# A change to a kernel

A Trainium2 kernel in Tile. Each change is traced through the code before it is run; then its result is given, and at the end why.

## The inputs

From the reference program:

~~~python
D_MODEL = 1024
BATCH = 1
SEQ = 2048
DEPTH = 1
CONV_WIDTH = D_MODEL // 2
CONV_K = 3
RWKV_WIDTH = D_MODEL - CONV_WIDTH
HEAD_SIZE = 64
RWKV_HEADS = RWKV_WIDTH // HEAD_SIZE
D_DECAY_LORA = 64
D_AAA_LORA = 64
D_GATE_LORA = 128
D_FF = -(-8 * D_MODEL // (3 * 256)) * 256
N_MOD = 6
DEEPNORM_ALPHA = (2.0 * DEPTH) ** 0.25
DEEPNORM_BETA = (8.0 * DEPTH) ** -0.25
LN_EPS = 1e-5
GN_EPS = 64e-5
N_CONV_COLS = 3 * CONV_WIDTH
N_SHIFT_COLS = 3 * RWKV_WIDTH + D_DECAY_LORA + D_AAA_LORA + D_GATE_LORA
N_IN_COLS = N_CONV_COLS + N_SHIFT_COLS
kernel_name = "hymba_conv_rwkv7_deepnorm_adaln"
_drawn_inputs = setup_inputs
def setup_inputs(seed: int = 0) -> dict:
    key = jax.random.key(seed)
    ks = jax.random.split(key, 24)
    def nrm(k, shape, scale):
        return jax.random.normal(k, shape, jnp.float32) * scale
    L, D = DEPTH, D_MODEL
    return {
        "x": nrm(ks[0], (BATCH, SEQ, D), 1.0),
        "c": nrm(ks[1], (BATCH, D), 1.0),
        "w_mod": nrm(ks[2], (L, D, N_MOD * D), 0.1 * D ** -0.5),
        "b_mod": nrm(ks[3], (L, N_MOD * D), 0.02),
        "w_in": nrm(ks[4], (L, D, N_IN_COLS), D ** -0.5),
        "conv_w": nrm(ks[5], (L, CONV_K, CONV_WIDTH), CONV_K ** -0.5),
        "mu_shift": jax.random.uniform(ks[6], (L, N_SHIFT_COLS), jnp.float32),
        "w0": jax.random.uniform(ks[7], (L, RWKV_WIDTH), jnp.float32, -5.0, -1.0),
        "w_decay_up": nrm(ks[8], (L, D_DECAY_LORA, RWKV_WIDTH), 0.1 * D_DECAY_LORA ** -0.5),
        "a0": nrm(ks[9], (L, RWKV_WIDTH), 0.1),
        "a_up": nrm(ks[10], (L, D_AAA_LORA, RWKV_WIDTH), 0.1 * D_AAA_LORA ** -0.5),
        "g_up": nrm(ks[11], (L, D_GATE_LORA, RWKV_WIDTH), D_GATE_LORA ** -0.5),
        "k_k": 0.85 + nrm(ks[12], (L, RWKV_WIDTH), 0.02),
        "k_a": 1.0 + nrm(ks[13], (L, RWKV_WIDTH), 0.02),
        "r_k": nrm(ks[14], (L, RWKV_HEADS, HEAD_SIZE), 0.1),
        "lnx_g": 1.0 + nrm(ks[15], (L, RWKV_WIDTH), 0.02),
        "lnx_b": nrm(ks[16], (L, RWKV_WIDTH), 0.02),
        "w_out": nrm(ks[17], (L, D, D), DEEPNORM_BETA * D ** -0.5),
        "ln1_g": 1.0 + nrm(ks[18], (L, D), 0.02),
        "ln1_b": nrm(ks[19], (L, D), 0.02),
        "w_ffn_in": nrm(ks[20], (L, D, 2 * D_FF), D ** -0.5),
        "w_ffn_out": nrm(ks[21], (L, D_FF, D), DEEPNORM_BETA * D_FF ** -0.5),
        "ln2_g": 1.0 + nrm(ks[22], (L, D), 0.02),
        "ln2_b": nrm(ks[23], (L, D), 0.02),
    }
def setup_inputs(seed=0):
    import zlib
    import numpy as np
    out = dict(_drawn_inputs(seed))
    spreads = {}
    factors = {'w_decay_up': 8.0,
     'a0': 7.069,
     'a_up': 7.212,
     'k_k': 32.986,
     'k_a': 8.0,
     'lnx_g': 23.344,
     'lnx_b': 24.348,
     'ln1_g': 2.793,
     'ln1_b': 2.72,
     'ln2_g': 7.95,
     'ln2_b': 8.219}
    for name, (base, spread) in spreads.items():
        noise = np.random.default_rng([zlib.crc32(name.encode()), seed]).standard_normal(out[name].shape)
        drawn = base * np.exp(spread * noise) if base else spread * noise
        out[name] = __import__('jax').numpy.asarray(drawn.astype(out[name].dtype))
    for name, factor in factors.items():
        out[name] = (out[name] * factor).astype(out[name].dtype)
    return out
~~~

## The kernel

This version passes the check below. Parts that the changes do not touch are left out, as marked.

~~~python
import collections
import functools
import itertools
import math
from contextlib import ExitStack
import concourse.bass as bass
import concourse.tile as tile
from concourse import mybir
from concourse._compat import with_exitstack
F32 = mybir.dt.float32
F32R = mybir.dt.float32r
AF = mybir.ActivationFunctionType
ALU = mybir.AluOpType
AX = mybir.AxisListType
PSUM = bass.MemoryType.PSUM
DRAM = bass.MemoryType.DRAM
P = 128
D = 1024
KT = D // P
S = 2048
# ... lines 21 to 24 left out
NQ = 4
QT = S // NQ
C = 64
NC_Q = QT // C
# ... lines 29 to 31 left out
MMB, RBB = 3, 2
ORDER = (
    ("u0", "u1", "c0", "c1", "u2", "u3", "c2", "c3"),
    ("u0", "u1", "c0", "c1", "u2", "u3", "c2", "c3", "f0", "o0"),
    ("u0", "u1", "c0", "c1", "u2", "u3", "c2", "c3"),
    ("u0", "u1", "c0", "u2", "u3", "c1", "c2", "c3", "o1", "o2"),
)
PE_K = (8, 2, 2, 2, 2, 2, 2, 2)
WARM = 13
AT = 8
AHEAD = 3
LAST = 4
# ... lines 44 to 50 stand in the diff
GN_EPS = 64e-5
KAPPA = 0.5 * math.exp(-0.5)
V_W0, V_A0, V_KK, V_KA, V_RK, V_LG, V_LB = 0, 4, 8, 12, 16, 20, 24
V_MU = 28
V_CW = 42
# ... lines 56 to 62 stand in the diff
        self.now, self.tasks = 0.0, []
    def spawn(self, task, lasting=False):
        self.tasks.append([self.now, None, task, lasting])
    def side(self):
# ... lines 67 to 78 left out
        more = True
        while more or any(last or not t[3] for t in self.tasks):
# ... lines 81 to 90 left out
def kernel_body(
# ... lines 92 to 106 left out
    cst: bass.AP,
# ... lines 108 to 110 left out
):
# ... lines 112 to 116 left out
    psum = ctx.enter_context(tc.tile_pool(name="psum", bufs=1, space=PSUM))
    yT = dram.tile([KT, P, S], F32, name="yT")
    h2d = dram.tile([KT, P, S], F32, name="h2d")
    xhd = dram.tile([S, D], F32, name="xhd")
    gtd = dram.tile([D], F32, name="gtd")
    fd = dram.tile([S // HT, 7, FK, P, 512], F32, name="fd")
    vecs = const.tile([P, NV], F32, name="vecs")
    load(out=vecs, in_=vec)
    cs = const.tile([P, KT], F32, name="cs")
    load(out=cs, in_=cT)
# ... lines 127 to 133 stand in the diff
    nhalf = const.tile([P, 16], F32, name="nhalf")
    dve.memset(nhalf, -0.5)
    pmod = const.tile([P, 40], F32, name="pmod")
    sh1, sc1p, gt1p, sh2, sc2 = (pmod[:, 8 * i:8 * i + 8] for i in range(5))
    s_c = const.tile([P, KT], F32, name="s_c")
    th_c = const.tile([P, KT], F32, name="th_c")
    act.activation(th_c, cs, AF.Tanh, scale=0.5)
    dve.scalar_tensor_tensor(out=s_c, in0=th_c, scalar=1.0, in1=cs, op0=ALU.add, op1=ALU.mult)
    dve.tensor_scalar(s_c, s_c, 0.5, None, ALU.mult)
    def mm_tile(name):
        return psum.tile([P, 512], F32, tag="mm", name=name, bufs=MMB)
    def mod_sums(macc):
# ... lines 146 to 150 left out
        pieces = [(j, kt, n) for j in range(4) for kt in range(KT) for n in range(2)]
        w = fetch(*pieces[0])
        for (j, kt, n), then in zip(pieces, pieces[1:] + [None]):
            acc, sk, w0 = macc[:, j, n * 512:(n + 1) * 512], s_c[:, kt:kt + 1], w
            w = then and fetch(*then)
            if kt == 0:
                act.activation(acc, w0, AF.Identity, scale=sk)
            else:
                act.activation(w0, w0, AF.Identity, scale=sk)
# ... lines 160 to 162 left out
        ps = mm_tile(f"psm{j}")
# ... lines 164 to 177 left out
        act.copy(out=hi, in_=raw)
        (lo_eng or pool).tensor_sub(lo, raw, hi)
    def mm3(ps, lh, ll, rh, rl, start, stop):
        pe.matmul(ps, lh, rh, start=start, stop=False)
        pe.matmul(ps, lh, rl, start=False, stop=False)
        pe.matmul(ps, ll, rh, start=False, stop=stop)
    wp = ctx.enter_context(tc.tile_pool(name="wp", bufs=1))
    hp_ = ctx.enter_context(tc.tile_pool(name="hp", bufs=1))
    lnp = ctx.enter_context(tc.tile_pool(name="lnp", bufs=1))
    done = set()
    s2 = const.tile([P, 8], F32, name="s2")
    b2 = const.tile([P, 8], F32, name="b2")
    def f512(tag, name, bufs, dt=F32):
# ... lines 191 to 198 left out
    def dense(mov, *tiles):
        pss = [mm_tile("d" + name) for _, name in tiles]
# ... lines 201 to 214 left out
    def norm_stats(z, u):
        st = lnp.tile([P, 2, 6], F32, tag="st", name="st" + u, bufs=5)
# ... lines 217 to 234 left out
    def out_proj(q, spawn, raws=None):
# ... lines 236 to 246 left out
        def add(n, mt):
            yield 0, 1.2
            pst = psum.tile([P, 4, P], F32, tag="rb", bufs=RBB, name=f"mtt{q}_{n}")
            for a in range(4):
                pe.transpose(pst[:, a, :], mt[:, a * P:(a + 1) * P], ident)
            xs = xz[:, :, n * P:(n + 1) * P]
            dve.scalar_tensor_tensor(out=xs, in0=xs, scalar=ALPHA, in1=pst, op0=ALU.mult, op1=ALU.add)
            yield 0.45, 0
        def norm():
# ... lines 256 to 264 left out
            for a in range(4):
                z = xz[:, a, :]
                t0 = q * QT + a * P
                for n in range(2):
                    ps = psum.tile([P, 4, P], F32, tag="rb", bufs=RBB, name=f"ht{q}_{a}_{n}")
                    for i in range(4):
                        k = 4 * n + i
                        pe.transpose(ps[:, i, :], z[:, k * P:(k + 1) * P], ident)
                    for i in range(4):
                        k = 4 * n + i
                        act.activation(hb[:, k, :], ps[:, i, :], AF.Identity, scale=s2[:, k:k + 1],
                                       bias=b2[:, k:k + 1])
# ... lines 277 to 279 left out
            done.add(("norm", q))
        for ns in ((0, 1), (2,), (3,), (4,), (5,), (6, 7)):
            pss = yield from dense(ys, *((wout[n], f"o{q}_{n}") for n in ns))
            if ns[0] == 0:
                while q and ("norm", q - 1) not in done:
                    yield None
                xz = lnp.tile([P, 4, D], F32, tag="xz", name=f"xz{q}", bufs=1)
                load(out=xz, in_=x[qs, :].rearrange("(a p) d -> p a d", p=P))
            for n, ps in zip(ns, pss):
                mt = lnp.tile([P, QT], F32, tag="mt", name=f"mt{q}_{n}", bufs=1)
                act.activation(mt, ps, AF.Identity, scale=gt1p[:, n:n + 1])
                spawn(add(n, mt))
        spawn(norm(), True)
    with ExitStack() as ph1:
        rw = ph1.enter_context(tc.tile_pool(name="rw", bufs=1))
        dsc = ph1.enter_context(tc.tile_pool(name="dsc", bufs=1, space=DRAM))
# ... lines 296 to 303 stand in the diff
        dve.tensor_scalar(nkk, vecs[:, V_KK:V_KK + 4], -1.0, None, ALU.mult)
# ... lines 305 to 310 stand in the diff
        blkr = rw.tile([P, P], F32R, name="blkr")
        carry = rw.tile([P, 2, 14], F32, name="carry")
        dve.memset(carry, 0.0)
        zcar = rw.tile([P, 4, 2], F32, name="zcar")
        dve.memset(zcar, 0.0)
# ... lines 316 to 326 stand in the diff
            pool.memset(Gfs[i], 0.0)
        def late_loads():
            load(out=kst, in_=cst)
            raw = f512("raw", "upraw", 3)
# ... lines 331 to 333 left out
            act.copy(out=blkr, in_=blk)
# ... lines 335 to 337 left out
        def t2k(tag, name, bufs=1, dt=F32):
            return rw.tile([P, QT], dt, tag=tag, name=name, bufs=bufs)
        def shifted(q, ps, i, o):
            a = t2k("A", "A", 1)
            act.activation(a, ps, AF.Identity, scale=omu[:, i:i + 1])
            m = mu[:, i:i + 1]
            dve.scalar_tensor_tensor(out=o[:, 1:QT], in0=ps[:, 0:QT - 1], scalar=m, in1=a[:, 1:QT],
                                     op0=ALU.mult, op1=ALU.add)
            dve.scalar_tensor_tensor(out=o[:, 0:1], in0=carry[:, q % 2, i:i + 1], scalar=m, in1=a[:, 0:1],
                                     op0=ALU.mult, op1=ALU.add)
            act.copy(out=carry[:, 1 - q % 2, i:i + 1], in_=ps[:, QT - 1:QT])
        def c3(ap):
            return ap.rearrange("p (c t) -> p c t", t=C)
# ... lines 351 to 359 stand in the diff
            for i, (w, t) in enumerate(((uph, th), (uph, tl), (upl, th))):
                for ps, hr in ((psz, slice(0, 64)), (psa, slice(64, 128))):
                    pe.matmul(ps, w[hr, cols], t[hr, :], start=i == 0, stop=i == 2)
            tz = t2k("tz", "tz" + u)
            act.activation(tz, psz, AF.Tanh, bias=w0h[:, hp:hp + 1], scale=0.5)
            dve.tensor_scalar(tz, tz, 1.0, None, ALU.add)
            cum = tz
            dve.tensor_tensor_scan(cum, rst, tz, 0.0, op0=ALU.mult, op1=ALU.add)
            Pi = t2k("Pi", "Pi" + u)
# ... lines 369 to 386 stand in the diff
            yield 1.0, 0, until("bt", n - 1)
# ... lines 388 to 464 stand in the diff
            for b in range(4):
                p0 = b * 32
                t0 = (b % 2) * 32
                load(out=Nd[b].rearrange("c s t -> s c t"), in_=Np[p0:p0 + 32, :, t0:t0 + 32])
            Ns = rw.tile([P, 1024], F32, tag="Ns", name="Ns" + u, bufs=1)
            load(out=Ns, in_=Nd.rearrange("b c s t -> (b c) (s t)").unsqueeze(0).to_broadcast([4, 32, 1024]))
# ... lines 471 to 477 left out
            def dots(*terms):
                vs = []
                for pr, (_, i0, i1) in zip(prs, terms):
                    shape = list(i0.shape)[1:]
                    v = pr[:, :math.prod(shape)]
                    v = v.rearrange("p (j k) -> p j k", k=shape[-1]) if len(shape) == 2 else \
                        v.rearrange("p (j t k) -> p j t k", k=shape[-1], t=shape[1])
                    dve.tensor_tensor(out=v, in0=i0, in1=i1, op=ALU.mult)
                    vs.append(v)
                for v, (o, _, _) in zip(vs, terms):
                    dve.tensor_reduce(out=o, in_=v, axis=AX.X, op=ALU.add)
            for t in range(1, 16):
                dots(*((g[:, :nj, t], g[:, :nj, :t + 1],
                        Nv[:, n0:n0 + t + 1, n0 + t].unsqueeze(1).to_broadcast([P, nj, t + 1]))
# ... lines 492 to 499 left out
            for b in range(4):
                p0 = b * 32
                t0 = (b % 2) * 32
                load(out=Gf[p0:p0 + 32, :, t0:t0 + 32], in_=Gd[b].rearrange("c j t -> j c t"))
            GT = rw.tile([P, NC_Q, 32], F32, tag="G", name="GT" + u, bufs=1)
            dve.transpose(out=GT, in_=Gf[:, :, 0:32])
            yield 0, D_PQ
            Q = rw.tile([P, NC_Q, 32], F32, tag="pr", name="Q" + u, bufs=2)
            psq = psum.tile([P, NC_Q, 32], F32, tag="sv", name="pq" + u, bufs=1)
            for c in range(NC_Q):
                for h in range(2):
                    p0 = h * 64
                    pe.matmul(psq[p0 + 32:p0 + 64, c, :], Np[p0:p0 + 32, c, 32:64], GT[p0:p0 + 32, c, :],
                              start=True, stop=True)
            for h in range(2):
                p0 = h * 64
                act.copy(out=Q[p0 + 32:p0 + 64], in_=psq[p0 + 32:p0 + 64])
            yield 1.0, 1.0
            psg = psum.tile([P, NC_Q, 32], F32, tag="sv", name="pg" + u, bufs=1)
            for c in range(NC_Q):
                for h in range(2):
                    p0 = h * 64
                    pe.matmul(psg[p0:p0 + 32, c, :], Q[p0 + 32:p0 + 64, c, :], Gf[p0 + 32:p0 + 64, c, 32:64],
                              start=True, stop=True)
            for h in range(2):
                p0 = h * 64
# ... lines 526 to 583 stand in the diff
            pool.tensor_scalar(ms, ms, -1.0 / C, None, ALU.mult)
            yc = rw.tile([P, NC_Q, C], F32, tag="yc", name="yc" + u, bufs=1)
            dve.tensor_tensor(out=yc, in0=y8, in1=ms.unsqueeze(2).to_broadcast([P, NC_Q, C]), op=ALU.add)
            ysq = rw.tile([P, NC_Q, C], F32, tag="yo", name="ysq" + u, bufs=1)
            act.activation(ysq, yc, AF.Square)
            vs = rw.tile([P, NC_Q], F32, tag="vs", name="vs" + u, bufs=2)
            dve.tensor_reduce(out=vs, in_=ysq, axis=AX.X, op=ALU.add)
            pool.tensor_scalar(vs, vs, 1.0 / C, GN_EPS, ALU.mult, ALU.add)
            pool.tensor_tensor(out=vs, in0=vs, in1=nhalf[:, 0:NC_Q], op=ALU.pow)
            pool.tensor_tensor(out=yc, in0=yc, in1=vs.unsqueeze(2).to_broadcast([P, NC_Q, C]), op=ALU.mult)
            yield 0, D_PT
            psT = psum.tile([P, 4, P], F32, tag="sv", name="pt" + u, bufs=1)
            for i in range(4):
                pe.transpose(psT[:, i, :], yc[:, 2 * i:2 * i + 2, :].rearrange("p h d -> p (h d)"), ident)
            yo = t2k("yo", "yo" + u)
            act.activation(yo, psT.rearrange("p c t -> p (c t)"), AF.Identity, scale=vecs[:, V_LG + hp:V_LG + hp + 1],
                           bias=vecs[:, V_LB + hp:V_LB + hp + 1])
            pool.tensor_tensor(out=yo, in0=yo, in1=bv, op=ALU.add)
            yield 0.43, D_G
            psG = psum.tile([P, 512], F32, tag="sv", name="g" + u, bufs=1)
            pe.matmul(psG, gu[:, cols], sg, start=True, stop=True)
            yg = t2k("yc", "yg" + u)
            dve.tensor_tensor(out=yg, in0=yo, in1=psG, op=ALU.mult)
            load(out=yT[4 + hp, :, q * QT:(q + 1) * QT], in_=yg)
            done.add(("tail", n))
            yield 0.86, 0
        def conv(q, g, hT, got):
            psc = got.pop(0) if got else (yield from dense(hT, (win[4 + g], f"{q}_{4 + g}")))[0]
            cg = t2k("cg", f"cg{q}_{g}")
            act.copy(out=cg, in_=psc)
            psu = got.pop(0) if got else (yield from dense(hT, (win[8 + g], f"{q}_{8 + g}")))[0]
            z = rw.tile([P, QT + 2], F32, tag="z", name=f"z{q}_{g}", bufs=1)
            pool.tensor_copy(z[:, 0:2], zcar[:, g, :])
            dve.tensor_tensor(out=z[:, 2:QT + 2], in0=cg, in1=psu, op=ALU.mult)
            pool.tensor_copy(zcar[:, g, :], z[:, QT:QT + 2])
            w = [vecs[:, V_CW + 4 * j + g:V_CW + 4 * j + g + 1] for j in range(3)]
            t = t2k("cg", f"zc{q}_{g}")
            act.activation(t, z[:, 0:QT], AF.Identity, scale=w[0])
            dve.scalar_tensor_tensor(out=t, in0=z[:, 1:QT + 1], scalar=w[1], in1=t, op0=ALU.mult, op1=ALU.add)
            dve.scalar_tensor_tensor(out=t, in0=z[:, 2:QT + 2], scalar=w[2], in1=t, op0=ALU.mult, op1=ALU.add)
            psb, = yield from dense(hT, (win[g], f"{q}_{g}"))
            dve.tensor_tensor(out=t, in0=t, in1=psb, op=ALU.mult)
            load(out=yT[g, :, q * QT:(q + 1) * QT], in_=t)
        class Inputs:
# ... lines 628 to 633 left out
            def make(self, k):
                q = self.q
                xr = lnp.tile([P, QT], F32, tag="xr", name=f"xr{q}_{k}", bufs=2)
                load(out=xr, in_=xT[k, :, q * QT:(q + 1) * QT])
                hh, hl = hpair(f"h{q}_{k}")
                act.activation(hh, xr, AF.Identity, scale=sc1p[:, k:k + 1], bias=sh1[:, k:k + 1])
                dve.tensor_scalar(xr, xr, sc1p[:, k:k + 1], sh1[:, k:k + 1], ALU.mult, ALU.add)
                dve.tensor_sub(hl, xr, hh)
                self.got.append((hh, hl))
        def start(hT):
            tiles = (24, 25, 12, 16, 20)
# ... lines 645 to 661 stand in the diff
            def fetch(n):
                mods.append(w_slots[2 * n:2 * n + 2])
                for j, w in enumerate(mods[n]):
                    for i in range(2):
                        load(out=w[i], in_=wmod1[1 - j, n, :, i * 512:(i + 1) * 512])
                xr = t2k(("tz", "Pi", "ta", "nb", "sq", "yo", "yc", "cg")[n], f"xr0_{n}")
                load(out=xr, in_=xT[n, :, 0:QT])
                xs.append(xr)
            def fetch_w(i, h):
                raws[i, h] = next(r_slots)
# ... lines 672 to 679 left out
            def sums(n):
                for j, kn in ((1, KT), (0, KT - PE_K[n])):
                    if kn:
                        acc = accs[n, j] = (macc[:, 0, n * P:(n + 1) * P] if j else
                                            rw.tile([P, P], F32, tag="G", name=f"acc{n}", bufs=1))
                        for kt in range(kn):
                            wk, sk = mods[n][1 - j][kt // 4][:, kt % 4 * P:(kt % 4 + 1) * P], s_c[:, kt:kt + 1]
                            if kt == 0:
                                dve.tensor_scalar(acc, wk, sk, None, ALU.mult)
                            else:
                                dve.scalar_tensor_tensor(out=acc, in0=wk, scalar=sk, in1=acc, op0=ALU.mult, op1=ALU.add)
            def operand(n):
                ps = psum.tile([P, 512], F32, tag=("sv", "ch", "y")[n % 3], name=f"psm0_{n}", bufs=1)
# ... lines 693 to 725 left out
            for k in range(KT):
# ... lines 727 to 736 left out
                for at, (n, m) in enumerate(passes):
                    if at == AT and k + 1 < KT:
# ... lines 739 to 742 left out
                    pe.matmul(pss[n], w[:, ks], r, start=k == 0 and m == 0, stop=k == KT - 1 and m == 1)
                    yield MM
            late_loads()
            return pss
        def low_rank(q, ps, ps2):
            t1 = t2k("r", f"lr{q}")
            shifted(q, ps, 12, t1)
            act.activation(t1[0:64], t1[0:64], AF.Tanh)
            th = t2k("th", f"th{q}", 1, F32R)
            tl = t2k("tl", f"tl{q}", 1, F32R)
            split(th, tl, t1, dve)
            sg = t2k("sg", f"sg{q}", 2)
            shifted(q, ps2, 13, sg)
            act.activation(sg, sg, AF.Tanh, scale=0.5)
            dve.tensor_scalar(sg, sg, 0.5, 0.5, ALU.mult, ALU.add)
            return th, tl, sg
        def rkv(q, hp, hT, lo, got):
            n = NHP * q + hp
            u = f"{q}_{hp}"
            ps = got.pop(0) if got else (yield from dense(hT, (win[12 + hp], f"{q}_{12 + hp}")))[0]
            r = t2k("r", "r" + u)
            shifted(q, ps, hp, r)
            ps = got.pop(0) if got else (yield from dense(hT, (win[16 + hp], f"{q}_{16 + hp}")))[0]
# ... lines 766 to 774 stand in the diff
                mod_cols(j, macc[:, j - 2, :])
            mod_row(macc[:, 3, :], rw)
            dve.tensor_scalar(gt1p, gt1p, 1.0, None, ALU.add)
# ... lines 778 to 783 left out
        def stream():
            for q in range(NQ):
# ... lines 786 to 788 left out
                if q == 0:
                    macc = lnp.tile([P, 4, D], F32, tag="xz", name="macc1", bufs=1)
                    sums = mod_sums(macc)
                    spawn(sums)
                todo = list(ORDER[q])
                while todo:
                    at = 0
                    while todo[at][0] == "u" and not ready(NHP * q + int(todo[at][1])):
                        at = next((j for j, x in enumerate(todo) if x[0] in "co"), None)
                        if at is None:
                            yield None
                            at = 0
                    kind, i = todo.pop(at)
# ... lines 802 to 827 left out
    def plus_minus(out, blocks, terms, eng=None):
        a, b = terms
        (eng or dve).tensor_tensor(out=out, in0=blocks[a], in1=blocks[b.lstrip("-")],
                                   op=ALU.subtract if b[0] == "-" else ALU.add)
# ... lines 832 to 840 left out
        def add(b, in0, in1, op=ALU.add):
            if (b, t) not in c:
                c[b, t] = temp(f"c{b}{u}")
            dve.tensor_tensor(out=c[b, t], in0=in0, in1=in1, op=op)
# ... lines 845 to 862 left out
    def bank(name):
        tag, bufs = next(banks)
        return psum.tile([P, 512], F32, tag=tag, name=name, bufs=bufs)
    with ExitStack() as ph2:
# ... lines 867 to 993 left out
                stats[half, b[0], t] = lnp.tile([P, 2, 6], F32, tag="st", name=f"st{half}_{b}_{t}", bufs=5)
# ... lines 995 to 1082 left out
        with tc.manual_schedule(engines={mybir.EngineType.PE}):
            for t, fs in enumerate(after(half, i)):
                ts = slice(t * P, (t + 1) * P)
                for m, (fh, fl, wh, wl) in enumerate(got3):
# ... lines 1087 to 1090 left out
def _arrays(inp):
# ... lines 1092 to 1100 left out
    assert vec.shape == (P, NV)
    f = np.float32
    pi = np.arange(P)
    cst = np.zeros((P, NK), f)
# ... lines 1105 to 1112 stand in the diff
            ginit[r * 32:(r + 1) * 32, 32 * i + 4 * r + i] = 1
    ginit[:, 128:384:17] = 1
    cst[:, K_RST:K_RST + QT] = (np.arange(QT) % C != 0)
    b_mod = inp["b_mod"][0].reshape(6, D)
    w_in = inp["w_in"][0]
    w_mod = inp["w_mod"][0].reshape(KT, P, 6, D)
    return dict(
        xT=c(inp["x"][0].T).reshape(KT, P, S),
        x=c(inp["x"][0]),
        cT=c(col(inp["c"][0])),
        wmod1=c(w_mod[:, :, :2].reshape(KT, P, 2, KT, P).transpose(2, 3, 1, 0, 4)).reshape(2, KT, P, KT * P),
        wmod2=c(w_mod[:, :, 2:].transpose(2, 0, 1, 3)),
        vec=c(vec),
        win=c(w_in.reshape(KT, P, -1, P).transpose(2, 1, 0, 3)),
        wup=c(np.concatenate([inp["w_decay_up"][0], inp["a_up"][0]], axis=0)),
        gup=c(inp["g_up"][0]),
        wout=c(inp["w_out"][0].reshape(KT, P, KT, P).transpose(2, 1, 0, 3)),
        wfi=c(inp["w_ffn_in"][0].reshape(KT, P, 2 * FT, P).transpose(2, 1, 0, 3)),
        wfo=c(inp["w_ffn_out"][0].reshape(FT, P, D)),
        rows=c(np.stack([inp["ln1_g"][0], inp["ln1_b"][0], inp["ln2_g"][0], inp["ln2_b"][0], b_mod[5]])),
        cst=cst,
        ginit=ginit,
    )
_OUTS = [((1, S, D), "float32")]
def kernel(**inputs):
# ... lines 1138 to 1144 left out
    for name, a in _arrays(inputs).items():
        arrays[f"in_{name}_dram"] = a
        args.append(nc.dram_tensor(f"in_{name}_dram", a.shape, _mybir.dt.from_np(a.dtype), kind="ExternalInput").ap())
    for i, (shape, dtype) in enumerate(_OUTS):
        dt = _mybir.dt.from_np(_np.dtype(dtype))
        args.append(nc.dram_tensor(f"out_{i}_dram", shape, dt, kind="ExternalOutput").ap())
# ... lines 1151 to 1155 left out
~~~

## The check

Each version is built for the chip and then run in the instruction-level simulator with its race detector on. The run must end, and the outputs must be finite and agree with the reference within bounds. A version can fail by a data race, a semaphore race, a deadlock, NaN or inf, wrong values, a read of memory that it has not written, or a refusal by the build. The simulator fills memory that was never written with NaN and refuses most reads of bytes that still belong to an earlier tile. Tile gives a tile its slot at its first write; tiles of one tag take their slots in the order in which the code first writes them, while other ready work may be reordered; a deadlock over slots is found when the kernel is built.

## Change 1, to the kernel above

~~~diff
--- before.py
+++ after.py
@@ -44,7 +44,7 @@
 D_M = 2.3
 D_M0 = 0.0
 D_N, D_H = 9.0, 2.7
-D_SS, D_B, D_SC, D_PQ, D_U, D_S, D_X, D_PT, D_G = 2.09, 7.34, 4.73, 36.62, 1.5, 1.81, 0.98, 12.0, 3.34
+D_SS, D_B, D_SC, D_PQ, D_EV, D_W, D_CH, D_PT, D_G = 2.09, 7.34, 4.73, 36.62, 0.7, 1.8, 1.0, 12.0, 3.34
 MM = 0.216
 ALPHA = 2.0 ** 0.25
 LN_EPS = 1e-5
@@ -56,7 +56,7 @@
 V_LN1G, V_LN1B = 54, 62
 V_BMOD = 70
 NV = 118
-K_ID, K_BLK, K_MASK, K_RST = 0, 128, 256, 512
+K_ID, K_BLK, K_STRICT, K_INCL, K_ID64, K_RST = 0, 128, 256, 320, 384, 512
 NK = 1024
 class Interleave:
     def __init__(self):
@@ -127,7 +127,8 @@
     kst = const.tile([P, NK], F32, name="kst")
     ident = kst[:, K_ID:K_ID + P]
     blk = kst[:, K_BLK:K_BLK + P]
-    mask = kst[:, K_MASK:K_MASK + 2 * P]
+    strict, incl, id64 = (kst[:, k:k + C].unsqueeze(1).to_broadcast([P, NC_Q, C])
+                          for k in (K_STRICT, K_INCL, K_ID64))
     rst = kst[:, K_RST:K_RST + QT]
     ones = const.tile([P, P], F32, name="ones")
     dve.memset(ones, 1.0)
@@ -296,8 +297,8 @@
         omu = rw.tile([P, 14], F32, name="omu")
         dve.tensor_scalar(omu, vecs[:, V_MU:V_MU + 14], -1.0, 1.0, ALU.mult, ALU.add)
         mu = vecs[:, V_MU:V_MU + 14]
-        hvec = rw.tile([P, 24], F32, name="hvec")
-        w0h, a0h, kkh, nkk, kah, omka = (hvec[:, 4 * i:4 * i + 4] for i in range(6))
+        hvec = rw.tile([P, 40], F32, name="hvec")
+        w0h, a0h, kkh, nkk, kah, omka, *halves = (hvec[:, 4 * i:4 * i + 4] for i in range(10))
         dve.tensor_scalar(w0h, vecs[:, V_W0:V_W0 + 4], 0.5, None, ALU.mult)
         dve.tensor_scalar(a0h, vecs[:, V_A0:V_A0 + 4], 0.5, None, ALU.mult)
         dve.tensor_scalar(kkh, vecs[:, V_KK:V_KK + 4], 0.5, None, ALU.mult)
@@ -305,6 +306,9 @@
         dve.tensor_scalar(kah, vecs[:, V_KA:V_KA + 4], 0.5, None, ALU.mult)
         dve.tensor_scalar(omka, vecs[:, V_KA:V_KA + 4], -0.5, 1.0, ALU.mult, ALU.add)
         k_k = vecs[:, V_KK:V_KK + 4]
+        for i, (low, high) in enumerate(((kkh, kah), (kkh, omka), (kah, kkh), (omka, kkh))):
+            dve.tensor_copy(halves[i][0:64], low[0:64])
+            dve.tensor_copy(halves[i][64:128], high[64:128])
         uph = rw.tile([P, 512], F32R, name="uph")
         upl = rw.tile([P, 512], F32R, name="upl")
         gu = rw.tile([P, 512], F32, name="gu")
@@ -316,11 +320,6 @@
         Sst = [rw.tile([P, C], F32, name=f"Sst{i}") for i in range(NHP)]
         for i in range(NHP):
             pool.memset(Sst[i], 0.0)
-        Az = rw.tile([P, NC_Q, 2, C], F32, name="Az")
-        pool.memset(Az, 0.0)
-        Rzs = [rw.tile([P, NC_Q, 2, C], F32, name=f"Rz{i}") for i in range(2)]
-        for i in range(2):
-            pool.memset(Rzs[i], 0.0)
         Gfs = [rw.tile([P, NC_Q, C], F32, name=f"Gf{i}") for i in range(2)]
         Gds = [dsc.tile([4, NC_Q, 32, 32], F32, name=f"Gd{i}") for i in range(2)]
         for i in range(2):
@@ -351,9 +350,15 @@
         def unit(n, q, hp, r, kx, vx, lo):
             u = f"{q}_{hp}"
             th, tl, sg = lo
+            heads = tuple(slice(h * 64, h * 64 + 64) for h in range(2))
             def until(what, i):
                 return lambda: i < 0 or (what, i) in done
-            v = vx[:, 0:QT]
+            def each(f):
+                for c in range(NC_Q):
+                    for h in range(2):
+                        f(c, h, heads[h], heads[1 - h])
+            def rb(name, shape=(NC_Q, C)):
+                return psum.tile([P, *shape], F32, tag="rb", bufs=RBB, name=name + u)
             cols = slice(hp * P, (hp + 1) * P)
             psz = mm_tile("z" + u)
             psa = psum.tile([P, 512], F32, tag="rb", bufs=RBB, name="a" + u)
@@ -369,18 +374,17 @@
             act.activation(Pi, cum, AF.Exp, scale=KAPPA)
             ta = t2k("ta", "ta" + u)
             act.activation(ta, psa, AF.Tanh, bias=a0h[:, hp:hp + 1], scale=0.5)
-            nb = t2k("nb", "nb" + u)
-            dve.tensor_scalar(nb, ta, kkh[:, hp:hp + 1], kkh[:, hp:hp + 1], ALU.mult, ALU.add)
+            x1, x2 = t2k("nb", "x1" + u), t2k("x2", "x2" + u)
+            for x, (m, o) in ((x1, halves[0:2]), (x2, halves[2:4])):
+                dve.tensor_scalar(x, ta, m[:, hp:hp + 1], o[:, hp:hp + 1], ALU.mult, ALU.add)
             mk = ta
-            dve.tensor_scalar(mk, ta, kah[:, hp:hp + 1], omka[:, hp:hp + 1], ALU.mult, ALU.add)
+            act.activation(mk, ta, AF.Identity, scale=kah[:, hp:hp + 1], bias=omka[:, hp:hp + 1])
             sq = t2k("sq", "sq" + u)
             act.activation(sq, kx, AF.Square, scale=k_k[:, hp:hp + 1])
             yield 1.3, D_SS
             pss = psum.tile([P, NC_Q], F32, tag="rb", bufs=RBB, name="ss" + u)
-            for c in range(NC_Q):
-                for h in range(2):
-                    hr = slice(h * 64, h * 64 + 64)
-                    pe.matmul(pss[hr, c:c + 1], sq[hr, c * C:(c + 1) * C], ones[hr, 0:1], start=True, stop=True)
+            each(lambda c, h, hr, kr: pe.matmul(pss[hr, c:c + 1], sq[hr, c * C:(c + 1) * C], ones[hr, 0:1],
+                                                start=True, stop=True))
             rn2 = rw.tile([P, NC_Q], F32, tag="rn2", name="rn2" + u, bufs=3)
             dve.tensor_scalar(rn2, pss, 1e-24, None, ALU.max)
             dve.reciprocal(rn2, rn2)
@@ -388,77 +392,74 @@
             kP = Pi
             dve.tensor_tensor(out=kP, in0=Pi, in1=kx, op=ALU.mult)
             BK = rw.tile([P, NC_Q, 2 * C], F32, tag="BK", name="BK" + u, bufs=1)
-            for h, eng in ((0, dve), (1, pool)):
-                hr = slice(h * 64, h * 64 + 64)
-                b0 = C * h
-                k0 = C - b0
-                eng.tensor_tensor(out=BK[hr, :, b0:b0 + C], in0=c3(kP[hr]), in1=c3(nb[hr]), op=ALU.mult)
-                eng.tensor_tensor(out=BK[hr, :, k0:k0 + C], in0=c3(kP[hr]), in1=c3(mk[hr]), op=ALU.mult)
+            dve.tensor_tensor(out=BK[:, :, 0:C], in0=c3(kP), in1=c3(x1), op=ALU.mult)
+            pool.tensor_tensor(out=BK[:, :, C:2 * C], in0=c3(kP), in1=c3(x2), op=ALU.mult)
             rk = t2k("sq", "rk" + u)
             pool.tensor_tensor(out=rk, in0=kx, in1=mk, op=ALU.mult)
             dve.scalar_tensor_tensor(out=rk, in0=rk, scalar=vecs[:, V_RK + hp:V_RK + hp + 1], in1=r,
                                      op0=ALU.mult, op1=ALU.mult)
             rkh, rkl = (t2k(tag, f"rk{x}{u}", 1, F32R) for x, tag in (("h", "nb"), ("l", "Pi")))
             split(rkh, rkl, rk, dve)
-            yield 0, D_B, until("chain", n - 2)
+            yield 0, D_B, until("y", n - 2)
             Pc = rw.tile([P, NC_Q, C + 1], F32, tag="Pc", name="Pc" + u, bufs=2)
             pool.memset(Pc[:, :, 0:1], 1.0)
             act.activation(Pc[:, :, 1:C + 1], c3(cum), AF.Exp, scale=-KAPPA)
-            Rz = Rzs[hp % 2]
-            for h in range(2):
-                hr = slice(h * 64, h * 64 + 64)
-                dve.scalar_tensor_tensor(out=Az[hr, :, h, :], in0=c3(kx[hr]), scalar=nkk[hr, hp:hp + 1],
-                                         in1=Pc[hr, :, 0:C], op0=ALU.mult, op1=ALU.mult)
-                pool.tensor_tensor(out=Rz[hr, :, h, :], in0=c3(r[hr]), in1=Pc[hr, :, 1:C + 1], op=ALU.mult)
-            VS = rw.tile([P, 2, NC_Q + 1, C], F32, tag="VS", name="VS" + u, bufs=2)
-            for c4 in range(NC_Q // 4):
-                ps = psum.tile([P, 4, P], F32, tag="rb", bufs=RBB, name=f"pv{u}_{c4}")
-                for ci in range(4):
-                    c = 4 * c4 + ci
-                    pe.transpose(ps[:, ci, :], vx[:, c * C:c * C + P], ident)
-                act.copy(out=VS[64:128, 0, 4 * c4 + 1:4 * c4 + 5], in_=ps[64:128, :, 0:C])
-                act.copy(out=VS[0:64, 1, 4 * c4:4 * c4 + 4], in_=ps[0:64, :, C:2 * C])
+            Ak = rw.tile([P, NC_Q, C], F32, tag="Ak", name="Ak" + u, bufs=1)
+            dve.scalar_tensor_tensor(out=Ak, in0=c3(kx), scalar=nkk[:, hp:hp + 1], in1=Pc[:, :, 0:C],
+                                     op0=ALU.mult, op1=ALU.mult)
+            R = rw.tile([P, NC_Q, C], F32, tag="R", name="R" + u, bufs=2)
+            pool.tensor_tensor(out=R, in0=c3(r), in1=Pc[:, :, 1:C + 1], op=ALU.mult)
+            VU = rw.tile([P, NC_Q, 2, C], F32, tag="VU", name="VU" + u, bufs=2)
+            ps = rb("v")
+            each(lambda c, h, hr, kr: pe.matmul(ps[kr, c, :], vx[hr, c * C:(c + 1) * C], ident[hr, hr],
+                                                start=True, stop=True))
+            for h, kr in enumerate(reversed(heads)):
+                act.copy(out=VU[kr, :, h, :], in_=ps[kr])
             psb = mm_tile("b" + u)
             pe.matmul(psb, blkr, rkh, start=True, stop=False)
             pe.matmul(psb, blkr, rkl, start=False, stop=True)
             bv = t2k("bv", "bv" + u, 3)
-            dve.tensor_tensor(out=bv, in0=psb, in1=v, op=ALU.mult)
+            dve.tensor_tensor(out=bv, in0=psb, in1=vx, op=ALU.mult)
             done.add(("prep", n))
-            yield 1.3, D_SC
-            def slot(h, c):
-                return NC_Q if h == 0 and c == 0 else c
-            ST = rw.tile([P, NC_Q, 2, 2, C], F32, tag="ST", name="ST" + u, bufs=2)
-            for c2 in range(NC_Q // 2):
-                ps = psum.tile([P, 2, 2, 2, C], F32, tag="rb", bufs=RBB, name=f"sc{u}_{c2}")
-                for ci in range(2):
-                    c = 2 * c2 + ci
-                    for i, z in enumerate((Az, Rz)):
-                        pe.matmul(ps[:, ci, i].rearrange("p h t -> p (h t)"), BK[:, c, :],
-                                  z[:, c].rearrange("p h t -> p (h t)"), start=True, stop=True)
-                dve.tensor_tensor(
-                    out=ST[:, 2 * c2:2 * c2 + 2].rearrange("p c i h t -> p c (i h t)"),
-                    in0=ps.rearrange("p c i h t -> p c (i h t)"),
-                    in1=mask.unsqueeze(1).to_broadcast([P, 2, 2 * P]), op=ALU.mult)
-                yield 0.86, 0.4
-            BTs = []
-            for c4 in range(NC_Q // 4):
-                BT = rw.tile([P, 4, 2 * C], F32, tag="BT", name=f"BT{u}_{c4}", bufs=4)
-                BTs.append(BT)
-                ps = psum.tile([P, 4, P], F32, tag="rb", bufs=RBB, name=f"bt{u}_{c4}")
+            yield 1.5, D_SC
+            first = tuple(slice(C * h, C * h + C) for h in range(2))
+            ps = rb("sn")
+            each(lambda c, h, hr, kr: pe.matmul(ps[hr, c, :], BK[hr, c, first[h]], Ak[hr, c, :], start=True, stop=True))
+            Np = rw.tile([P, NC_Q, C], F32, tag="Np", name="Np" + u, bufs=2)
+            dve.tensor_tensor(out=Np, in0=ps, in1=rn2.unsqueeze(2).to_broadcast([P, NC_Q, C]), op=ALU.mult)
+            yield 0.9, 0
+            AV = rw.tile([P, NC_Q, 2, C], F32, tag="AV", name="AV" + u, bufs=2)
+            ps1 = rb("at")
+            each(lambda c, h, hr, kr: pe.matmul(ps1[hr, c, :], Ak[hr, c, :], ident[hr, hr], start=True, stop=True))
+            act.copy(out=AV[:, :, 0, :], in_=ps1)
+            yield 0.9, 0
+            ps2 = rb("sk")
+            each(lambda c, h, hr, kr: pe.matmul(ps2[kr, c, :], BK[hr, c, first[1 - h]], Ak[hr, c, :],
+                                                start=True, stop=True))
+            AK = rw.tile([P, NC_Q, C], F32, tag="AK", name="AK" + u, bufs=1)
+            dve.tensor_tensor(out=AK, in0=ps2, in1=strict, op=ALU.mult)
+            yield 0.9, 0
+            BT, Ym = [], []
+            for h in range(2):
+                t = rw.tile([P, 4, 2 * C], F32, tag="BT", name=f"BT{u}_{h}", bufs=4)
+                ps3 = rb(f"bt{h}", (4, P))
                 for ci in range(4):
-                    pe.transpose(ps[:, ci, :], BK[:, 4 * c4 + ci, :], ident)
-                act.copy(out=BT, in_=ps)
-                yield 0.43, 0
+                    pe.transpose(ps3[:, ci, :], BK[:, 4 * h + ci, :], ident)
+                act.copy(out=t, in_=ps3)
+                BT.append(t)
+                yield 0.45, 0
+                t = rw.tile([P, NC_Q, C], F32, tag="Ym", name=f"Ym{u}_{h}", bufs=4)
+                ps4 = rb(f"sr{h}")
+                for c in range(NC_Q):
+                    pe.matmul(ps4[:, c, :], BK[heads[h], c, :], R[heads[h], c, :], start=True, stop=True)
+                dve.tensor_tensor(out=t, in0=ps4, in1=incl, op=ALU.mult)
+                Ym.append(t)
+                yield 0.9, 0
+            ps5 = rb("x")
+            each(lambda c, h, hr, kr: pe.matmul(ps5[hr, c, :], AK[kr, c, :], VU[kr, c, h, :], start=True, stop=True))
+            act.copy(out=AV[:, :, 1, :], in_=ps5)
             done.add(("bt", n))
-            yield 0, 0, until("solve", n - 1)
-            Np = rw.tile([P, NC_Q, C], F32, tag="Np", name="Np" + u, bufs=1)
-            for h in range(2):
-                hr = slice(h * 64, h * 64 + 64)
-                dve.tensor_tensor(out=Np[hr], in0=ST[hr, :, 0, h, :],
-                                   in1=rn2[hr].unsqueeze(2).to_broadcast([64, NC_Q, C]), op=ALU.mult)
-            for h in range(2):
-                hr = slice(h * 64, h * 64 + 64)
-                act.copy(out=ST[hr, :, 0, h, :], in_=Az[hr, :, h, :])
+            yield 0.9, 0, until("solve", n - 1)
             Gf = Gfs[hp % 2]
             Nd = dsc.tile([4, NC_Q, 32, 32], F32, tag="Nd", name="Nd" + u, bufs=2)
             Gd = Gds[hp % 2]
@@ -526,58 +527,51 @@
                 act.copy(out=Gf[p0:p0 + 32, :, 32:64], in_=psg[p0:p0 + 32])
             done.add(("solve", n))
             yield 1.0, 1.0
-            for h in range(2):
-                hr = slice(h * 64, h * 64 + 64)
-                pool.tensor_copy(VS[hr, h, slot(h, 0), :], Sst[hp][hr])
-            yield 0, 0, until("chain", n - 1)
+            yield 0, 0, until("y", n - 1)
+            WT = rw.tile([P, NC_Q, C], F32, tag="WT", name="WT" + u, bufs=1)
+            for c4 in range(2):
+                cs4 = slice(4 * c4, 4 * c4 + 4)
+                ps = rb(f"w{c4}", (4, 2, C))
+                for ci in range(4):
+                    for hr in heads:
+                        pe.matmul(ps[hr, ci].rearrange("p i t -> p (i t)"), Gf[hr, 4 * c4 + ci, :],
+                                  AV[hr, 4 * c4 + ci].rearrange("p i t -> p (i t)"), start=True, stop=True)
+                rn = rn2[:, cs4].unsqueeze(2).to_broadcast([P, 4, C])
+                dve.tensor_tensor(out=WT[:, cs4, :], in0=ps[:, :, 0, :], in1=rn, op=ALU.mult)
+                for h, hr in enumerate(heads):
+                    dve.tensor_tensor(out=VU[hr, cs4, h, :], in0=ps[hr, :, 1, :], in1=rn[hr], op=ALU.mult)
+                yield 0.9, D_W if c4 else 0
+            ps = rb("m")
+            each(lambda c, h, hr, kr: pe.matmul(ps[hr, c, :], WT[hr, c, :], BT[c // 4][hr, c % 4, hr],
+                                                start=True, stop=True))
+            MT = rw.tile([P, NC_Q, C], F32, tag="MT", name="MT" + u, bufs=1)
+            dve.tensor_tensor(out=MT, in0=ps, in1=id64, op=ALU.add)
+            yield 0.9, 0
+            ps1 = rb("ry")
+            each(lambda c, h, hr, kr: pe.matmul(ps1[hr, c, :], WT[hr, c, :], Ym[h][hr, c, :], start=True, stop=True))
+            dve.tensor_tensor(out=R, in0=ps1, in1=R, op=ALU.add)
+            S = rw.tile([P, NC_Q, C], F32, tag="S", name="S" + u, bufs=1)
+            act.copy(out=S[:, 0, :], in_=Sst[hp])
+            psS = psum.tile([P, NC_Q, C], F32, tag="ch", name="s" + u, bufs=1)
+            each(lambda c, h, hr, kr: pe.matmul(psS[hr, c, :], BT[c // 4][:, c % 4, hr], VU[:, c, h, :],
+                                                start=c == 0, stop=False, skip_group_check=True))
+            yield 1.8, D_EV, until("tail", n - 1)
             psY = psum.tile([P, NC_Q // 2, 2, C], F32, tag="y", name="y" + u, bufs=1)
-            VUs = []
+            def yo(c, h):
+                return psY[c % 2 * 64:c % 2 * 64 + 64, c // 2, h, :]
             for c in range(NC_Q):
-                psX = psum.tile([P, C], F32, tag="ch", name=f"x{u}_{c}", bufs=1)
-                for h in range(2):
-                    pe.matmul(psX[h * 64:h * 64 + 64, :], ST[:, c, 0, h, :], VS[:, h, slot(h, c), :], start=True, stop=True)
-                Xs = rw.tile([P, C], F32, tag="Xs", name=f"xs{u}_{c}", bufs=2)
-                dve.tensor_copy(Xs, psX)
-                VU = rw.tile([P, 2, C], F32, tag="VU", name=f"VU{u}_{c}", bufs=4)
-                act.copy(out=VU[64:128, 0], in_=VS[64:128, 0, slot(0, c)])
-                act.copy(out=VU[0:64, 1], in_=VS[0:64, 1, c])
-                yield 0.23, D_U
-                psU = psum.tile([P, C], F32, tag="ch", name=f"u{u}_{c}", bufs=1)
-                for h in range(2):
-                    hr = slice(h * 64, h * 64 + 64)
-                    pe.matmul(psU[hr, :], Gf[hr, c, :], Xs[hr, :], start=True, stop=True)
-                dve.tensor_scalar(VU[0:64, 0], psU[0:64, :], rn2[0:64, c:c + 1], None, ALU.mult)
-                dve.tensor_scalar(VU[64:128, 1], psU[64:128, :], rn2[64:128, c:c + 1], None, ALU.mult)
-                SP = rw.tile([P, C], F32, tag="SP", name=f"sp{u}_{c}", bufs=2)
-                for h in range(2):
-                    hr = slice(h * 64, h * 64 + 64)
-                    act.activation(SP[hr, :], VS[hr, h, slot(h, c), :], AF.Identity, scale=Pc[hr, c, C:C + 1])
-                yield 0.23, D_S
-                psS = psum.tile([P, C], F32, tag="ch", name=f"s{u}_{c}", bufs=1)
-                for h in range(2):
-                    hr = slice(h * 64, h * 64 + 64)
-                    pe.matmul(psS[hr, :], BTs[c // 4][:, c % 4, hr], VU[:, h], start=True, stop=True)
-                if c < NC_Q - 1:
-                    for h in range(2):
-                        hr = slice(h * 64, h * 64 + 64)
-                        dve.scalar_tensor_tensor(out=VS[hr, h, c + 1, :], in0=psS[hr, :], scalar=Pc[hr, c, C:C + 1],
-                                                 in1=SP[hr, :], op0=ALU.mult, op1=ALU.add)
-                else:
-                    dve.scalar_tensor_tensor(out=Sst[hp], in0=psS, scalar=Pc[:, c, C:C + 1],
-                                             in1=SP, op0=ALU.mult, op1=ALU.add)
-                VUs.append(VU)
-                if c % 2:
-                    for h in range(2):
-                        for i in range(2):
-                            for cy in (c - 1, c):
-                                yo = psY[cy % 2 * 64:cy % 2 * 64 + 64, c // 2, h, :]
-                                if i == 0:
-                                    pe.matmul(yo, ST[:, cy, 1, h, :], VUs[cy][:, h], start=True, stop=False)
-                                else:
-                                    pe.matmul(yo, Rz[:, cy, h, :], VS[:, h, slot(h, cy), :], start=False, stop=True)
-                if c == NC_Q - 1:
-                    done.add(("chain", n))
-                yield 0.9 if c % 2 else 0.2, D_X
+                for h, hr in enumerate(heads):
+                    pe.matmul(psS[hr, c, :], MT[hr, c, :], S[hr, c, :], start=False, stop=True, skip_group_check=True)
+                dve.tensor_scalar(S[:, c + 1, :] if c < NC_Q - 1 else Sst[hp], psS[:, c, :], Pc[:, c, C:C + 1], None,
+                                  ALU.mult)
+                if c == 0:
+                    each(lambda c, h, hr, kr: pe.matmul(yo(c, h), Ym[h][:, c, :], VU[:, c, h, :],
+                                                        start=c < 2 and h == 0, stop=False, skip_group_check=True))
+                yield 0.15 if c else 1.0, D_CH if c else 0.2
+            each(lambda c, h, hr, kr: pe.matmul(yo(c, h), R[hr, c, :], S[hr, c, :], start=False, stop=True,
+                                                skip_group_check=True))
+            done.add(("y", n))
+            yield 0.9, 0
             y8 = psY.rearrange("p c h d -> p (c h) d")
             ms = rw.tile([P, NC_Q], F32, tag="ms", name="ms" + u, bufs=2)
             dve.tensor_reduce(out=ms, in_=y8, axis=AX.X, op=ALU.add)
@@ -645,17 +639,18 @@
             pss = [psum.tile([P, 512], F32, tag=tag, name=f"d0_{i}", bufs=bufs)
                    for i, (tag, bufs) in zip(tiles, (("mm", MMB),) * 3 + (("rb", RBB),) * 2)]
             macc = lnp.tile([P, 4, D], F32, tag="xz", name="macc0", bufs=1)
-            sts = [rw.tile([P, 2, KT * P], F32, tag="ST", name=f"wm0_st{i}", bufs=2) for i in range(2)]
-            w_slots = [macc[:, 1 + i, :] for i in range(3)] + [st[:, i, :] for st in sts for i in range(2)]
+            w_slots = [macc[:, 1 + i, :] for i in range(3)]
+            w_slots += [rw.tile([P, KT * P], F32, tag="AV", name=f"wm0_ax{i}", bufs=2) for i in range(2)]
+            yms = [[rw.tile([P, 512], F32, tag="Ym", name=f"wm0_ym{i}{j}", bufs=4) for j in range(2)] for i in range(2)]
             w_slots += [rw.tile([P, KT * P], F32, tag=tag, name=f"wm0_{tag}", bufs=1) for tag in ("Ns", "BK")]
-            w_slots = [(w[:, 0:512], w[:, 512:1024]) for w in w_slots]
+            w_slots = [(w[:, 0:512], w[:, 512:1024]) for w in w_slots] + yms
             w_slots = [[temp(f"wm0_{i}_{j}") for j in range(2)] for i in range(4)] + w_slots + w_slots[:3]
             r_slots = [lnp.tile([P, D], F32, tag="hb", name="r0_hb", bufs=1)]
-            r_slots += [rw.tile([P, D], F32, tag="VS", name=f"r0_VS{i}", bufs=2) for i in range(2)]
+            r_slots += [rw.tile([P, D], F32, tag="VU", name=f"r0_VU{i}", bufs=2) for i in range(2)]
             r_slots = [r[:, i * 512:(i + 1) * 512] for r in r_slots for i in range(2)]
             r_slots = itertools.cycle(r_slots + [f512("raw", f"r0_{i}", 3) for i in range(3)])
             p_slots = iter((("BT", 4),) * 4 + (("bv", 3),) * 2 + (("pr", 2),) * 2 + (("sg", 2),) * 2
-                           + (("Np", 1), ("bv", 3)))
+                           + (("Np", 2), ("bv", 3)))
             b1p = rw.tile([P, KT], F32, tag="rn2", name="b1p", bufs=3)
             dve.tensor_scalar(b1p, vecs[:, V_BMOD + KT:V_BMOD + 2 * KT], 1.0, None, ALU.add)
             mods, xs, raws, ws, accs = [], [], {}, {}, {}
@@ -766,9 +761,8 @@
             kx = t2k("k", "k" + u)
             shifted(q, ps, 4 + hp, kx)
             ps = got.pop(0) if got else (yield from dense(hT, (win[20 + hp], f"{q}_{20 + hp}")))[0]
-            vx = rw.tile([P, QT + C], F32, tag="v", name="v" + u, bufs=1)
-            shifted(q, ps, 8 + hp, vx[:, 0:QT])
-            pool.tensor_copy(vx[:, QT:QT + C], vx[:, 0:C])
+            vx = t2k("v", "v" + u)
+            shifted(q, ps, 8 + hp, vx)
             spawn(unit(n, q, hp, r, kx, vx, lo))
         def finish_mod(macc):
             for j in (2, 3, 4):
@@ -1105,8 +1099,9 @@
     cst[:, K_ID:K_ID + P] = np.eye(P)
     cst[:, K_BLK:K_BLK + P] = pi[:, None] // 64 == pi[None, :] // 64
     s, t = pi[:, None] % 64, pi[None, :]
-    cst[:, K_MASK:K_MASK + P] = s < t % 64
-    cst[:, K_MASK + P:K_MASK + 2 * P] = s <= t % 64
+    cst[:, K_STRICT:K_STRICT + C] = s < t[:, :C]
+    cst[:, K_INCL:K_INCL + C] = s <= t[:, :C]
+    cst[:, K_ID64:K_ID64 + C] = s == t[:, :C]
     ginit = np.zeros((P, 384), f)
     for r in range(4):
         for i in range(4):
~~~

### Trace

1. The hunks, in order.
- Delay constants are renamed to `D_EV, D_W, D_CH`; they affect pacing only.
- `kst` columns become `strict` 256:320, `incl` 320:384, `id64` 384:448, each broadcast to [128, 8, 64].
- `hvec` grows to 40 columns; four `halves` are filled by partition half.
- `Az` and `Rzs`, the zero-padded operands, go with their memsets.
- Helpers `heads`, `each`, `rb` are added.
- `x1` (tag nb) and `x2` replace `nb`; `mk` moves to ScalarE; `BK` takes two writes.
- The gate becomes `until("y", n - 2)`; new tags Ak, R, AV, AK, Ym; VU changes shape; Np gets 2 buffers and loses its mask; the unit's "rb" matmuls now contract over 64 rows, its BT transposes still over 128.
- The chain is rewritten: tags WT, MT, S; `psS` (ch) and `psY` (y), each 512 fp32, one bank; "chain" becomes "y".
- `start` borrows AV, Ym, VU, Np; `vx` shrinks to 512 columns; the host masks follow.

2. Do `x1` and `x2` reproduce the old blocks? `x1` is `ta*kkh+kkh` on partitions 0:64 and `ta*kah+omka` on 64:128; `x2` is the reverse. So head 0 has B in columns 0:64 and head 1 has B in 64:128, as `b0 = C * h` gave. `mk` overwrites `ta` after both reads, a dependency on one tile. `rkh` takes the nb slot after the `BK` write that last reads `x1`, and that write needs nothing from `rkh`.

3. Borrowed slots in `start`: 3 + 2 + 2 + 2 = 9 pairs, plus 4 temporaries and 3 repeats, gives 16, which `w_slots[2 * n:2 * n + 2]` needs for n = 0..7. Four Ym tiles meet `bufs=4`, two AV and two VU tiles meet `bufs=2`.

4. SBUF per partition. Removed: Az 4096, Rz 8192, ST 16384, VS 9216, old VU 2048, Xs 512, SP 512, v 256, in all 41216 bytes. Added: x2, Ak, AK, WT, MT, S and one more Np at 2048 each (14336), R 4096, VU, AV, Ym at 8192 each, hvec 64, in all 43072. Growth is 1856 bytes; the total cannot be formed from the printed lines.

5. Who writes `VU` before each read? `act.copy(out=VU[kr, :, h, :], in_=ps[kr])` fills partitions 64:128 for h = 0 and 0:64 for h = 1, and `ps5` reads exactly `VU[kr, c, h, :]`. The other halves come from `out=VU[hr, cs4, h, :]` for c4 = 0, 1, before `psS` reads `VU[:, c, h, :]`. `AV[:, :, 0]` and `AV[:, :, 1]` are both copied before the "w" matmuls. `S[:, 0]` comes from `Sst[hp]`, `S[:, c + 1]` from trip c, and trip 7 writes `Sst[hp]`. Every read has its writer.

6. Can a slot wait close a cycle? Pc, R, VU, AV, Np (2 buffers) and BT, Ym (4 buffers, two a unit) are written behind `until("y", n - 2)`, and unit n − 2 has issued its last reads of them before `done.add(("y", n))`. Ak and AK (1 buffer) follow `until("bt", n - 1)`. WT, MT, S and `psS` follow `until("y", n - 1)`; `psY` follows `until("tail", n - 1)`. Each of the unit's "rb" tiles is read before the next yield. `ready` is left out, so whether it names "chain" is not known.

7. Does the unmasked `Np` matter? The printed solve reads `Nv[:, n0:n0 + t + 1, n0 + t]`, rows up to the diagonal, and `Np[p0:p0 + 32, c, 32:64]`, an upper block. The lower triangle is untouched there. The treatment of the diagonal lies in lines left out. The largest `Pi` is exp(0.303 × 128), about 7e16, finite in fp32.

8. The algebra. `WT` = rn·Gᵀ·Aᵀ is [s, d]. `MT` = WTᵀ·Bᵀ + I, and `psS` = BTᵀ·VU + MTᵀ·S, scaled by `Pc[:, c, C]`, equals the old `psS*Pc + SP`. `R` + WTᵀ·`Ym[h][hr]` folds the state part of U into the output. `Ym[0]` has B rows on 0:64, matching U in `VU[0:64, c, 0]`; head 1 mirrors it.

9. Written-bits. The Trainium skill, "PSUM — Partial Sum Buffer", states that a first matmul clears the bits of the whole bank on the quadrants it writes, and that later ones overwrite where the bit is clear. In `psS`, `start=c == 0` clears quadrants 0–1 (h = 0) and 2–3 (h = 1); c = 1..7 overwrite fresh columns; the `MT` matmuls add. In `psY`, `start=c < 2 and h == 0` clears 0–1 at c = 0 and 2–3 at c = 1, before any other write to those quadrants. Both accumulate correctly. VectorE's read of `psS[:, c, :]` against the next `MT` matmul is a two-engine pair on one tile, which Tile orders.

10. Row tiles sharing a bank. The same skill page states that two TensorE writes from different row tiles of one tiling mode into one bank and quadrant collide, and that software must synchronise them. Tile gives two TensorE instructions queue order only.
- "ss", "sn", "at", "w", "m", "ry" and the `MT` matmuls: rows `hr`, output `hr`, so the two row tiles write disjoint quadrants.
- "v", "sk": rows `hr`, output `kr`; "x": rows `kr`, output `hr`; again disjoint.
- `ps4`: one row tile `heads[h]` per tile, a new tile for each h.
- First `each` on `psS` and on `psY`: all 128 rows.
None of these puts both row tiles on one quadrant.

11. The last `each`: `pe.matmul(yo(c, h), R[hr, c, :], S[hr, c, :], start=False, stop=True, ...)`, with `yo` = `psY[c % 2 * 64:c % 2 * 64 + 64, c // 2, h, :]`. The output partitions depend on c, the rows on h.
- c = 0, h = 0: rows 0:64, partitions 0:64, columns 0:64.
- c = 0, h = 1: rows 64:128, partitions 0:64, columns 64:128.
- c = 3: both heads write partitions 64:128, columns 128:192 and 192:256.
- c = 7: partitions 64:128, columns 384:448 and 448:512.
Does anything separate the pair? They are neighbours on the queue, all of `S` and `R` is ready, and their columns differ, so no data dependency links them. The Trainium skill, "TensorE: Matmul & The Clock Gate", shows matmuls on different row groups running together, a few nanoseconds apart. The removed `pe.matmul(yo, Rz[:, cy, h, :], VS[:, h, slot(h, cy), :], ...)` used all 128 rows through the zero padding of `Rz`, and that protection left with `Rzs`. Two row tiles now write one bank and quadrant, 64 fp32 columns each, unordered.

12. Weighing. Steps 2, 3, 5, 8, 9 and 10 close on printed lines, and step 6 does but for `ready`. Open on unseen lines are the 1856 bytes of SBUF, `ready` and the diagonal of `Ns`; these are only possible. The conflict of step 11 stands in every unit and is first met at c = 0 of unit 0. The version is expected to build and then fail on a PSUM bank conflict in `psY`.

Verdict before the run: it fails with a data race (chance of passing: 17 in 100).

### Result

The version failed with a data race.

~~~text
PsumBankConflict: PSUM bank conflict (core 0): PE WRITE(y0_0_1840) and the earlier PE WRITE(y0_0_1840) both use PSUM bank 7, partitions 0-31, and nothing orders them: the earlier instruction is PE instruction #806 and engine PE is only synchronized with PE instructions through #793. PSUM collision: two Tensor Engine matmuls from different row tiles (stationary operands at SBUF partitions 0 and 64, tiling mode 64x64) write the same PSUM bank quadrant (partitions 0-63 and 0-63) without ordering. The PE array runs different row tiles of one tiling mode concurrently; on trn2 this is NRT error 1004 (PSUM_COLLISION) at 4 or more fp32 columns per matmul and silently wrong sums at 1-2 columns.
Prior Instruction I-1960 :  PE Matmult out=[dt.float32@y0_0_1840_set:[[512, 64], [1, 64]]] in=[dt.float32@S0_0_1724_set:[[512, 64], [1, 64]], dt.float32@R0_0_814_set:[[512, 64], [1, 64]]] start_tensor_calc=False stop_tensor_calc=True tile_size=(64, 64) tile_position=(0, 0) 
Current Instruction I-1961 :  PE Matmult out=[dt.float32@y0_0_1840_set+64:[[512, 64], [1, 64]]] in=[dt.float32@S0_0_1724_set+32768:[[512, 64], [1, 64]], dt.float32@R0_0_814_set+32768:[[512, 64], [1, 64]]] start_tensor_calc=False stop_tensor_calc=True tile_size=(64, 64) tile_position=(64, 0) 
~~~

## Trying a fix

Step 11 found this fault. I-1960 and I-1961 are the h = 0 and h = 1 matmuls at c = 0, row tiles 0 and 64, both into partitions 0-63 of bank 7. Putting each head's output on `hr` separates them without another bank; the final transpose must follow.

~~~diff
--- before.py
+++ after.py
@@ -557,7 +557,5 @@
                                                 start=c == 0, stop=False, skip_group_check=True))
             yield 1.8, D_EV, until("tail", n - 1)
-            psY = psum.tile([P, NC_Q // 2, 2, C], F32, tag="y", name="y" + u, bufs=1)
-            def yo(c, h):
-                return psY[c % 2 * 64:c % 2 * 64 + 64, c // 2, h, :]
+            psY = psum.tile([P, NC_Q, C], F32, tag="y", name="y" + u, bufs=1)
             for c in range(NC_Q):
                 for h, hr in enumerate(heads):
@@ -566,12 +564,12 @@
                                   ALU.mult)
                 if c == 0:
-                    each(lambda c, h, hr, kr: pe.matmul(yo(c, h), Ym[h][:, c, :], VU[:, c, h, :],
-                                                        start=c < 2 and h == 0, stop=False, skip_group_check=True))
+                    each(lambda c, h, hr, kr: pe.matmul(psY[hr, c, :], Ym[h][:, c, :], VU[:, c, h, :],
+                                                        start=c == 0, stop=False, skip_group_check=True))
                 yield 0.15 if c else 1.0, D_CH if c else 0.2
-            each(lambda c, h, hr, kr: pe.matmul(yo(c, h), R[hr, c, :], S[hr, c, :], start=False, stop=True,
+            each(lambda c, h, hr, kr: pe.matmul(psY[hr, c, :], R[hr, c, :], S[hr, c, :], start=False, stop=True,
                                                 skip_group_check=True))
             done.add(("y", n))
             yield 0.9, 0
-            y8 = psY.rearrange("p c h d -> p (c h) d")
+            y8 = psY
             ms = rw.tile([P, NC_Q], F32, tag="ms", name="ms" + u, bufs=2)
             dve.tensor_reduce(out=ms, in_=y8, axis=AX.X, op=ALU.add)
@@ -587,7 +585,6 @@
             pool.tensor_tensor(out=yc, in0=yc, in1=vs.unsqueeze(2).to_broadcast([P, NC_Q, C]), op=ALU.mult)
             yield 0, D_PT
-            psT = psum.tile([P, 4, P], F32, tag="sv", name="pt" + u, bufs=1)
-            for i in range(4):
-                pe.transpose(psT[:, i, :], yc[:, 2 * i:2 * i + 2, :].rearrange("p h d -> p (h d)"), ident)
+            psT = psum.tile([P, NC_Q, C], F32, tag="sv", name="pt" + u, bufs=1)
+            each(lambda c, h, hr, kr: pe.matmul(psT[hr, c, :], yc[hr, c, :], ident[hr, hr], start=True, stop=True))
             yo = t2k("yo", "yo" + u)
             act.activation(yo, psT.rearrange("p c t -> p (c t)"), AF.Identity, scale=vecs[:, V_LG + hp:V_LG + hp + 1],
~~~

Rows 0:64 now write only partitions 0:64, and rows 64:128 only 64:128, in `psY` and `psT`. The start at c = 0 clears each head's quadrants once. Statistics remain per head and time step; 16 small transposes restore channel-by-time order with column 64*c + t. Both tiles still fill one bank. The build already passed, so the main remaining risk is a numerical fault such as the unmasked diagonal of `Np`, whose treatment is unseen. Chance of passing: 77 in 100.

The patched version passed the check.

The pass confirms the new layout and the transposes that fit it, though no run tested any of the three hunks alone; the patched version was not run on a chip. It is a cure, with no wait added: the two heads' 64-row matmuls now write disjoint quadrants. The statement above that rows 0:64 write only partitions 0:64 of `psY`, and rows 64:128 only 64:128, holds for those matmuls alone; the first `each` on `psY` still contracts over all 128 rows, as one row tile, into each half. Given up are the packing of two time chunks on the partitions of `psY` and four full transposes, which become sixteen 64-row matmuls.

## Why change 1 failed

The rule that decides the case comes from the failing run's message and from the Trainium skill, "PSUM — Partial Sum Buffer", which agree: two row tiles of one tiling mode may not write one bank quadrant without ordering. Before the change the zero-padded `Rz[:, cy, h, :]` spanned all 128 rows, so there was one row tile. A chip would be harmed: these matmuls write 64 columns each.

The trace in hindsight. The trace's verdict was right. Step 11 decided it, by listing operand rows against output partitions and by noticing that the padding of `Rz` had gone. The sums of step 4 recount to 41216, 43072 and 1856 bytes. Steps 4, 6 and 7 rested on left-out lines: the space total, `ready`, the diagonal of `Np`. The failing version built, which settles the space doubt. The patched version changes only the layout of `psY` and the transposes into `psT`, so its pass settles `ready` and the unmasked `Np` for the simulator. The fault hid no second one.

To carry over. When a change drops zero padding so that a matmul contracts over 64 rows in place of 128, list each matmul's operand rows against its output bank and partitions. Matmuls of one tiling mode from rows 0:64 and 64:128 into one PSUM bank need disjoint quadrants, or something must order them.
